# A change to a kernel

A Trainium2 kernel in Tile. Each change is traced through the code before it is run; then its result is given, and at the end why.

## The inputs

From the reference program:

~~~python
D_MODEL = 1024
BATCH = 1
SEQ = 1024
DEPTH = 2
N_A = max(1, DEPTH // 2)
N_B = DEPTH - N_A
D_CONV = D_MODEL
CONV_K = 3
N_HEADS = 16
HEAD_DIM = D_MODEL // N_HEADS
D_ATTN = N_HEADS * HEAD_DIM
Q_BLOCK = 128
EPS = 1e-6
kernel_name = "yoco_shortconv_stickbreaking_adaln"
_drawn_inputs = setup_inputs
def setup_inputs(seed: int = 0) -> dict:
    key = jax.random.key(seed)
    ks = jax.random.split(key, 20)
    D = D_MODEL
    nrm = lambda k, shape, s: jax.random.normal(k, shape, jnp.float32) * s
    return {
        "x": nrm(ks[0], (BATCH, SEQ, D), 1.0),
        "c": nrm(ks[1], (BATCH, D), 1.0),
        "a_mod_w": nrm(ks[2], (N_A, D, 3 * D), 0.02),
        "a_mod_b": nrm(ks[3], (N_A, 3 * D), 0.01),
        "a_norm_g": 1.0 + nrm(ks[4], (N_A, D), 0.02),
        "a_w_in": nrm(ks[5], (N_A, D, 4 * D_CONV), D ** -0.5),
        "a_conv_w": nrm(ks[6], (N_A, CONV_K, D_CONV), CONV_K ** -0.5),
        "a_w_out": nrm(ks[7], (N_A, D_CONV, D), D_CONV ** -0.5),
        "kv_mod_w": nrm(ks[8], (D, 2 * D), 0.02),
        "kv_mod_b": nrm(ks[9], (2 * D,), 0.01),
        "kv_norm_g": 1.0 + nrm(ks[10], (D,), 0.02),
        "w_kv": nrm(ks[11], (D, 2 * D_ATTN), D ** -0.5),
        "b_mod_w": nrm(ks[12], (N_B, D, 3 * D), 0.02),
        "b_mod_b": nrm(ks[13], (N_B, 3 * D), 0.01),
        "b_norm_g": 1.0 + nrm(ks[14], (N_B, D), 0.02),
        "b_w_qz": nrm(ks[15], (N_B, D, 2 * D_ATTN), D ** -0.5),
        "b_w_out": nrm(ks[16], (N_B, D_ATTN, D), D_ATTN ** -0.5),
        "final_norm_g": 1.0 + nrm(ks[17], (D,), 0.02),
    }
def setup_inputs(seed=0):
    import zlib
    import numpy as np
    out = dict(_drawn_inputs(seed))
    spreads = {}
    factors = {'a_mod_b': 3.91,
     'a_norm_g': 3.72,
     'kv_mod_b': 8.0,
     'kv_norm_g': 8.0,
     'b_mod_b': 8.0,
     'b_norm_g': 8.0,
     'final_norm_g': 2.885}
    for name, (base, spread) in spreads.items():
        noise = np.random.default_rng([zlib.crc32(name.encode()), seed]).standard_normal(out[name].shape)
        drawn = base * np.exp(spread * noise) if base else spread * noise
        out[name] = __import__('jax').numpy.asarray(drawn.astype(out[name].dtype))
    for name, factor in factors.items():
        out[name] = (out[name] * factor).astype(out[name].dtype)
    return out
~~~

## The kernel

This version passes the check below.

~~~python
import math
from contextlib import ExitStack
import concourse.bass as bass
import concourse.tile as tile
from concourse import mybir
from concourse._compat import with_exitstack
from concourse.masks import make_identity, make_upper_triangular
F32 = mybir.dt.float32
F32R = mybir.dt.float32r
AF = mybir.ActivationFunctionType
ALU = mybir.AluOpType
AX = mybir.AxisListType.X
P = 128
D = 1024
T = 1024
KT = D // P
HALF = 512
NH = T // HALF
DH = 64
NPAIR = 8
EPS = 1e-6
NSFX = 5
SPILL = NPAIR - 2
EARLY = 4
WARM = (6, 6, 3)
WARM_X = 8
REST = (0, 0, 4, 0, 0, 0, 0, 0)
CHUNKS = ((0, 512), (512, 768), (768, 1024))
C_C, C_AB, C_KVB, C_BB, C_AG, C_KVG, C_BG, C_FG, C_CW = 0, 8, 32, 48, 72, 80, 88, 96, 104
@with_exitstack
def decoder_kernel(ctx, tc, vecs, xT, a_mod, kv_mod, b_mod, w_in, w_out_a, w_kv, w_qz, w_out_b, outT):
    nc = tc.nc
    PSUM = bass.MemoryType.PSUM
    const = ctx.enter_context(tc.tile_pool(name="const", bufs=1))
    wpool = ctx.enter_context(tc.tile_pool(name="wpool", bufs=1))
    xk = ctx.enter_context(tc.tile_pool(name="xk", bufs=16))
    dram = ctx.enter_context(tc.tile_pool(name="dram", bufs=1, space=bass.MemoryType.DRAM))
    psum = ctx.enter_context(tc.tile_pool(name="psum", bufs=1, space=PSUM))
    PS_BUFS = {"mm": 2, "z": 2, "tr": 2, "o": 2}
    seq = [0]
    last = {}
    def ps_tile(tag):
        return psum.tile([P, HALF], F32, name=f"ps_{tag}", tag=tag, bufs=PS_BUFS[tag])
    def ps_any():
        tags = ("mm", "z", "tr")
        seq[0] += 1
        return ps_tile(tags[seq[0] % len(tags)])
    vec = const.tile([P, 128], F32, name="vec")
    nc.sync.dma_start(vec, vecs)
    ident = const.tile([P, P], F32, name="ident")
    make_identity(nc, ident)
    floor = const.tile([P, HALF + P], F32, name="floor")
    nc.gpsimd.memset(floor[:, :HALF], 0.0)
    make_upper_triangular(nc, floor[:, HALF:])
    minus = const.tile([P, 1], F32, name="minus")
    nc.gpsimd.memset(minus, -1.0)
    cs = const.tile([P, 8], F32, name="cs")
    nc.scalar.activation(cs, vec[:, C_C:C_C + 8], AF.Sigmoid)
    nc.vector.tensor_mul(cs, cs, vec[:, C_C:C_C + 8])
    one = const.tile([P, 1], F32, name="one")
    nc.gpsimd.memset(one, 1.0)
    x1_dram = dram.tile([KT, P, T], F32, name="x1_dram")
    og_dram = [dram.tile([NPAIR, P, T], F32, name=f"og_{part}") for part in ("hi", "lo")]
    def raw_tile():
        return wpool.tile([P, KT * P], F32, name="raw", tag="raw", bufs=3)
    def sum_groups(out, src):
        n = src.shape[1] // P
        for c0 in range(0, n, 4):
            w = min(4, n - c0)
            ps = ps_tile("o")
            for i in range(w):
                nc.tensor.transpose(ps[:, i * P:(i + 1) * P], src[:, (c0 + i) * P:(c0 + i + 1) * P], ident)
            nc.vector.tensor_reduce(out[:, c0:c0 + w], ps[:, :w * P].rearrange("p (n k) -> p n k", k=P), AX, ALU.add)
            yield slice(c0, c0 + w)
    def column_sums(out, src):
        for _ in sum_groups(out, src):
            pass
    def column_totals(terms, n):
        ps = ps_tile("o")[:, :n]
        for k, (src, factor) in enumerate(terms):
            for i in range(n):
                nc.tensor.matmul(ps[:, i:i + 1], lhsT=src[:, i * P:(i + 1) * P], rhs=factor,
                                 start=(k == 0 and i == 0), stop=(k == len(terms) - 1 and i == n - 1))
        return ps
    def gemv(w, part, stage=None):
        acc = tmp.tile([P, D], F32, name="gacc", tag="gacc", bufs=1)
        width = D if stage else HALF
        for kt in range(KT):
            for c0 in range(0, D, width):
                raw = stage() if stage else tmp.tile([P, HALF], F32, name="graw", tag="graw", bufs=3)
                nc.sync.dma_start(raw, w[kt * P:(kt + 1) * P, part * D + c0:part * D + c0 + width])
                sl = slice(c0, c0 + width)
                if kt == 0:
                    nc.vector.tensor_scalar(acc[:, sl], raw, cs[:, 0:1], None, op0=ALU.mult)
                else:
                    nc.vector.scalar_tensor_tensor(acc[:, sl], raw, cs[:, kt:kt + 1], acc[:, sl],
                                                   op0=ALU.mult, op1=ALU.add)
        return acc
    def warm(src, n):
        for _ in range(n):
            nc.tensor.matmul(ps_tile("z")[:, :P], lhsT=src[:, :P], rhs=src[:, :P], start=True, stop=True)
    def mod_vec(w, part, bias_col, name, stage=None, gain_col=None):
        acc = gemv(w, part, stage)
        s = const.tile([P, 8], F32, name="gsum", tag="gsum", bufs=2)
        v = const.tile([P, 8], F32, name=name)
        b0 = bias_col + 8 * part
        for c in sum_groups(s, acc):
            nc.vector.tensor_add(v[:, c], s[:, c], vec[:, b0 + c.start:b0 + c.stop])
            if gain_col is not None:
                nc.vector.scalar_tensor_tensor(v[:, c], v[:, c], 1.0, vec[:, gain_col + c.start:gain_col + c.stop],
                                               op0=ALU.add, op1=ALU.mult)
        return v
    def split(hi, lo, full, lo_eng):
        nc.scalar.activation(hi, full, AF.Copy)
        lo_eng.tensor_tensor(lo, full, hi.bitcast(F32), op=ALU.subtract)
    def load_weights(src, gain=None, hi_tag="whi", lo_tag="wlo", pool=None, bufs=2, stage=None, shift=None):
        raw = (stage or raw_tile)()
        nc.sync.dma_start(raw, src)
        hi = (pool or wpool).tile([P, KT * P], F32R, name="whi", tag=hi_tag, bufs=bufs)
        lo = (pool or wpool).tile([P, KT * P], F32R, name="wlo", tag=lo_tag, bufs=bufs)
        if gain is None:
            terms = raw
        else:
            with tc.issue_after(last["x1"].ins):
                terms = scaled(raw, gain, shift)
        split(hi, lo, raw, nc.gpsimd)
        return terms, hi, lo
    def scaled(raw, gain, shift):
        terms = shift_terms(raw, shift)
        raw3 = raw.rearrange("p (k n) -> p k n", k=KT)
        nc.vector.tensor_tensor(raw3, raw3, gain.unsqueeze(2).broadcast_to([P, KT, P]), op=ALU.mult)
        return terms
    def shift_terms(raw, shift):
        acc = const.tile([P, P], F32, name="bacc", tag="bacc", bufs=3)
        nc.vector.tensor_scalar(acc, raw[:, 0:P], shift[:, 0:1], None, op0=ALU.mult)
        for kt in range(1, KT):
            nc.vector.scalar_tensor_tensor(
                acc, raw[:, kt * P:(kt + 1) * P], shift[:, kt:kt + 1], acc, op0=ALU.mult, op1=ALU.add)
        return acc
    def shift_bias(acc, tag):
        bias = const.tile([P, 1], F32, name="bias", tag="bias", bufs=8)
        ps = ps_tile(tag)
        nc.tensor.transpose(ps[:, :P], acc, ident)
        nc.vector.tensor_reduce(bias, ps[:, :P], AX, ALU.add)
        return bias
    def linear(ps, w, ah, al, sl, kts=range(KT)):
        hi, lo = w
        for kt in kts:
            wh, wl = hi[:, kt * P:(kt + 1) * P], lo[:, kt * P:(kt + 1) * P]
            nc.tensor.matmul(ps, lhsT=wh, rhs=ah[kt][:, sl], start=(kt == kts[0]), stop=False)
            nc.tensor.matmul(ps, lhsT=wh, rhs=al[kt][:, sl], start=False, stop=False)
            nc.tensor.matmul(ps, lhsT=wl, rhs=ah[kt][:, sl], start=False, stop=(kt == kts[-1]))
    def rms_columns(ssq, lo_t=0, hi_t=T, more=None, total=None):
        n = (hi_t - lo_t) // P
        v = const.tile([P, 8], F32, name="rv", tag="rv", bufs=2)[:, :n]
        y = const.tile([P, 8], F32, name="ry", tag="ry", bufs=2)[:, :n]
        t = const.tile([P, 8], F32, name="rt", tag="rt", bufs=2)[:, :n]
        if total is not None:
            pass
        elif more is None:
            column_sums(v, ssq[:, lo_t:hi_t])
            total = v
        else:
            total = column_totals([(ssq[:, lo_t:hi_t], one), (more, one)], n)
        nc.vector.tensor_scalar(v, total, 1.0 / D, EPS, op0=ALU.mult, op1=ALU.add)
        I32 = mybir.dt.int32
        nc.vector.tensor_scalar(t.bitcast(I32), v.bitcast(I32), 1, None, op0=ALU.arith_shift_right)
        nc.vector.tensor_scalar(y.bitcast(I32), t.bitcast(I32), -1.0, float(0x5F3759DF), op0=ALU.mult, op1=ALU.add)
        for _ in range(3):
            nc.vector.tensor_mul(t, y, y)
            nc.vector.scalar_tensor_tensor(t, t, -0.5, v, op0=ALU.mult, op1=ALU.mult)
            nc.vector.scalar_tensor_tensor(y, t, 1.5, y, op0=ALU.add, op1=ALU.mult)
        return y
    def row_block(y, c0, w):
        pb = ps_tile("o")
        for i in range(w):
            nc.tensor.transpose(pb[:, i * P:(i + 1) * P], y[:, c0 + i:c0 + i + 1].broadcast_to([P, P]), ident)
        return pb[:, :w * P]
    def rms_rows(y, rbc, lo_t=0, hi_t=T):
        n = (hi_t - lo_t) // P
        for c0 in range(0, n, 4):
            w = min(4, n - c0)
            nc.vector.tensor_copy(rbc[:, lo_t + c0 * P:lo_t + (c0 + w) * P], row_block(y, c0, w))
    def rms_scale(ssq, rbc, lo_t=0, hi_t=T):
        rms_rows(rms_columns(ssq, lo_t, hi_t), rbc, lo_t, hi_t)
    def halves():
        return [slice(h * HALF, (h + 1) * HALF) for h in range(NH)]
    papw = ExitStack()
    yk = papw.enter_context(tc.tile_pool(name="yk", bufs=16))
    tmp = papw.enter_context(tc.tile_pool(name="tmpa", bufs=1))
    def stile():
        return tmp.tile([P, HALF], F32, name="s", tag="s", bufs=11)
    rbc_a = const.tile([P, T], F32, name="rbc", tag="rbc", bufs=1)
    def ytile():
        return xk.tile([P, T], F32, name="stage", tag="xk")
    M_B, M_C, M_U, M_Z = 0, 1, 2, 3
    def gain_half(c, out):
        acc = tmp.tile([P, HALF], F32, name="hacc", tag="graw", bufs=3)
        cols = slice(D + c * HALF, D + (c + 1) * HALF)
        for kt in range(0, KT, 2):
            raw = ytile()
            nc.sync.dma_start(raw.rearrange("p (k n) -> p k n", k=2),
                              a_mod[kt * P:(kt + 2) * P, cols].rearrange("(k p) n -> p k n", p=P))
            for k, sl in enumerate(halves()):
                if kt + k == 0:
                    nc.vector.tensor_scalar(acc, raw[:, sl], cs[:, 0:1], None, op0=ALU.mult)
                else:
                    nc.vector.scalar_tensor_tensor(acc, raw[:, sl], cs[:, kt + k:kt + k + 1], acc,
                                                   op0=ALU.mult, op1=ALU.add)
            if c == 0 and kt // 2 < len(WARM):
                warm(raw, WARM[kt // 2])
            if kt + 2 < KT:
                yield
        column_sums(out, acc)
        b0 = C_AB + KT + 4 * c
        nc.vector.tensor_add(out, out, vec[:, b0:b0 + 4])
        nc.vector.scalar_tensor_tensor(out, out, 1.0, vec[:, C_AG + 4 * c:C_AG + 4 * c + 4], op0=ALU.add, op1=ALU.mult)
        yield
    gain_a = [const.tile([P, 4], F32, name=f"gain_a{c}") for c in range(2)]
    for _ in gain_half(0, gain_a[0]):
        pass
    rest = gain_half(1, gain_a[1])
    first = {M_C: load_weights(w_in[M_C * KT], stage=ytile)}
    xh, xl = [], []
    ssq = ps_tile("o")[:, :KT]
    for kt in range(KT):
        xr = ytile()
        nc.sync.dma_start(xr, xT[kt * P:(kt + 1) * P, :])
        if kt == 0:
            warm(xr, WARM_X)
        h = yk.tile([P, T], F32R, name="xh", tag="yk")
        l = yk.tile([P, T], F32R, name="xl", tag="yk")
        for sl in halves() if kt < 2 else (slice(0, T),):
            g = gain_a[kt // 4][:, kt % 4:kt % 4 + 1]
            nc.scalar.activation(h[:, sl], xr[:, sl], AF.Copy, scale=g)
            nc.vector.scalar_tensor_tensor(l[:, sl], xr[:, sl], g, h[:, sl].bitcast(F32), op0=ALU.mult, op1=ALU.subtract)
        xh.append(h)
        xl.append(l)
        if kt == 0:
            first[M_U] = load_weights(w_in[M_U * KT], stage=ytile)
        nc.scalar.activation(xr, xr, AF.Square)
        with tc.high_priority():
            for i in range(KT):
                nc.tensor.matmul(ssq[:, i:i + 1], lhsT=xr[:, i * P:(i + 1) * P], rhs=one,
                                 start=(kt == 0 and i == 0), stop=(kt == KT - 1 and i == KT - 1))
        if kt == 3:
            raw_b = ytile()
            nc.sync.dma_start(raw_b, w_in[M_B * KT])
        for _ in range(REST[kt]):
            next(rest)
        if kt == 3:
            hi_b, lo_b = (tmp.tile([P, 2 + T], F32R, name="wb", tag="v", bufs=2)[:, :T] for _ in range(2))
            split(hi_b, lo_b, raw_b, nc.gpsimd)
            first[M_B] = raw_b, hi_b, lo_b
    def lin(w):
        out = []
        for sl in halves():
            ps = ps_any()
            linear(ps, w, xh, xl, sl)
            out.append(ps)
        return out
    for m in (M_C, M_U):
        pss = lin(first[m][1:])
        first[m] = first[m][0], [stile() for _ in pss]
        for s, ps in zip(first[m][1], pss):
            nc.scalar.activation(s, ps, AF.Copy)
    with tc.high_priority():
        y_a = rms_columns(None, total=ssq)
        shift_a = mod_vec(a_mod, 0, C_AB, "shift_a", ytile)
        rms_rows(y_a, rbc_a)
    first[M_B] = first[M_B][0], lin(first[M_B][1:])
    def modulated(x, gain, rms, shift, hi, lo):
        nc.vector.scalar_tensor_tensor(x, x, gain, rms, op0=ALU.mult, op1=ALU.mult)
        nc.scalar.activation(hi, x, AF.Identity, bias=shift)
        nc.vector.scalar_tensor_tensor(lo, x, shift, hi.bitcast(F32), op0=ALU.add, op1=ALU.subtract)
    nh = [xk.tile([P, T], F32R, name="nh", tag="xk") for _ in range(KT)]
    nl = [xk.tile([P, T], F32R, name="nl", tag="xk") for _ in range(KT)]
    with tc.high_priority():
        for sl in halves():
            for kt in range(KT):
                x = stile()
                nc.sync.dma_start(x, xT[kt * P:(kt + 1) * P, sl])
                modulated(x, gain_a[kt // 4][:, kt % 4:kt % 4 + 1], rbc_a[:, sl], shift_a[:, kt:kt + 1],
                          nh[kt][:, sl], nl[kt][:, sl])
    PARTS = [("gate_a", a_mod, 2, C_AB, None), ("shift_kv", kv_mod, 0, C_KVB, None),
             ("gain_kv", kv_mod, 1, C_KVB, C_KVG), ("shift_b", b_mod, 0, C_BB, None),
             ("gain_b", b_mod, 1, C_BB, C_BG), ("gate_b", b_mod, 2, C_BB, None)]
    mods = {}
    def late(m):
        if m in first:
            raw, pss = first[m]
        else:
            w = load_weights(w_in[m * KT])
            raw, pss = w[0], lin(w[1:])
        out = []
        bias = shift_bias(shift_terms(raw, shift_a), "o")
        for sl, ps in zip(halves(), pss):
            s = ps if m in (M_C, M_U) else stile()
            nc.vector.tensor_mul(s, ps, rbc_a[:, sl])
            nc.scalar.activation(s, s, AF.Identity, bias=bias)
            out.append(s)
        return out
    def proj(m, j):
        if j == 0:
            return late(m)
        w = load_weights(w_in[m * KT + j])[1:]
        out = []
        for sl in halves():
            ps = ps_any()
            linear(ps, w, nh, nl, sl)
            out.append(ps)
        return out
    yh, yl = [], []
    for j in range(KT):
        def cw(i):
            c0 = C_CW + i * KT + j
            return vec[:, c0:c0 + 1]
        v = tmp.tile([P, 2 + T], F32, name="v", tag="v", bufs=2)
        nc.vector.memset(v[:, 0:2], 0.0)
        yh_j = yk.tile([P, T], F32R, name="yh", tag="yk")
        yl_j = yk.tile([P, T], F32R, name="yl", tag="yk")
        sc = proj(M_C, j)
        if j > 0:
            for h, ps in enumerate(sc):
                sc[h] = stile()
                nc.scalar.activation(sc[h], ps, AF.Copy)
        su = proj(M_U, j)
        if j == 0:
            ready = proj(M_B, 0), proj(M_Z, 0)
        cvs = []
        for h in range(NH):
            o = h * HALF
            nc.vector.tensor_mul(v[:, 2 + o:2 + o + HALF], su[h], sc[h])
            cv = stile()
            nc.scalar.activation(cv, v[:, 2 + o:2 + o + HALF], AF.Copy, scale=cw(2))
            nc.vector.scalar_tensor_tensor(cv, v[:, 1 + o:1 + o + HALF], cw(1), cv, op0=ALU.mult, op1=ALU.add)
            nc.vector.scalar_tensor_tensor(cv, v[:, o:o + HALF], cw(0), cv, op0=ALU.mult, op1=ALU.add)
            cvs.append(cv)
        sb = ready[0] if j == 0 else proj(M_B, j)
        for h in range(NH):
            nc.vector.tensor_mul(cvs[h], sb[h], cvs[h])
        sz = ready[1] if j == 0 else proj(M_Z, j)
        for h, sl in enumerate(halves()):
            sg = stile()
            nc.scalar.activation(sg, sz[h], AF.Sigmoid)
            nc.vector.tensor_mul(sg, sz[h], sg)
            nc.gpsimd.tensor_tensor(sg, sg, cvs[h], op=ALU.mult)
            split(yh_j[:, sl], yl_j[:, sl], sg, nc.gpsimd)
        yh.append(yh_j)
        yl.append(yl_j)
        if 2 <= j < 2 + len(PARTS):
            name, w, part, bcol, gcol = PARTS[j - 2]
            mods[name] = mod_vec(w, part, bcol, name, gain_col=gcol)
    x1h = [xk.tile([P, T], F32R, name="x1h", tag="xk") for _ in range(KT)]
    x1l = [xk.tile([P, T], F32R, name="x1l", tag="xk") for _ in range(KT)]
    for sl in halves():
        ssq1 = tmp.tile([P, HALF], F32, name="ssq1", tag="graw", bufs=3)
        xs = []
        for j in range(KT):
            w = load_weights(w_out_a[j])[1:]
            xr = stile()
            xs.append(xr)
            nc.sync.dma_start(xr, xT[j * P:(j + 1) * P, sl])
            ps = ps_any()
            linear(ps, w, yh, yl, sl)
            nc.vector.scalar_tensor_tensor(xr, ps, mods["gate_a"][:, j:j + 1], xr, op0=ALU.mult, op1=ALU.add)
            nc.sync.dma_start(x1_dram[j, :, sl], xr)
            if j == 0:
                nc.scalar.activation(ssq1, xr, AF.Square)
            else:
                sq = tmp.tile([P, HALF], F32, name="sq1", tag="graw", bufs=3)
                nc.scalar.activation(sq, xr, AF.Square)
                if j < KT - 1:
                    nc.vector.tensor_add(ssq1, ssq1, sq)
        with tc.high_priority():
            scale = row_block(rms_columns(ssq1, 0, HALF, sq), 0, 4)
            for kt, x in enumerate(xs):
                nc.vector.tensor_mul(x, x, scale)
                nc.scalar.activation(x1h[kt][:, sl], x, AF.Copy)
                last["x1"] = nc.vector.tensor_tensor(x1l[kt][:, sl], x, x1h[kt][:, sl].bitcast(F32), op=ALU.subtract)
        if sl.start == 0:
            def first_raw(raw, w, m):
                nc.sync.dma_start(raw, w)
                return raw, scaled(raw, mods["gain_" + m], mods["shift_" + m])
            firsts = [
                first_raw(tmp.tile([P, D], F32, name="raw1", tag="gacc", bufs=1), w_kv[0], "kv"),
                first_raw(tmp.tile([P, 2 + T], F32, name="raw1", tag="v", bufs=2)[:, :T], w_qz[0], "b"),
                first_raw(raw_tile(), w_kv[NPAIR], "kv")]
    def parts(raw, pool=wpool, tags=("whi", "wlo"), bufs=2):
        hi, lo = (pool.tile([P, KT * P], F32R, name=n, tag=t, bufs=bufs) for n, t in zip(("whi", "wlo"), tags))
        split(hi, lo, raw, nc.gpsimd)
        return hi, lo
    first_w = [parts(raw) for raw, _ in firsts[:2]]
    papw.close()
    att = ctx.enter_context(tc.tile_pool(name="att", bufs=1, reuse_waits="tile"))
    sfx = [att.tile([P, T + 1], F32, name=f"sfx{i}") for i in range(NSFX)]
    for t in sfx:
        nc.vector.memset(t[:, T:], 1.0)
    nrow = [0]
    vt = att.tile([P, 1 + HALF], F32, name="vt")
    def next_sfx():
        nrow[0] += 1
        return sfx[nrow[0] % NSFX]
    def prepared(src, gain, shift):
        terms, hi, lo = load_weights(src, gain, shift=shift)
        return with_bias((hi, lo), terms)
    def with_bias(w, terms):
        bias = []
        def late():
            if not bias:
                bias.append(shift_bias(terms, "mm"))
            return bias[0]
        return w, late
    def projected(w, sl, ps_get=lambda: ps_tile("mm")):
        ps = ps_get()
        linear(ps, w, x1h, x1l, sl)
        return ps
    def half(a):
        return slice(a * DH, (a + 1) * DH)
    def project_qkv(p):
        def qk_tile(name):
            return att.tile([P, T], F32R, name=name, tag="qk", bufs=10)
        def move(dst, src):
            nc.sync.dma_start(dst.bitcast(F32), src.bitcast(F32))
        def evacuate(src, bias, hi, lo):
            bias = bias()
            nc.scalar.activation(hi, src, AF.Identity, bias=bias)
            nc.vector.scalar_tensor_tensor(lo, src, bias, hi.bitcast(F32), op0=ALU.add, op1=ALU.subtract)
        A, B = half(0), half(1)
        kl = [qk_tile("kl") for _ in range(2)]
        kh = [qk_tile("kh") for _ in range(2)]
        def keys(sl, t, bias):
            evacuate(t, bias, kh[0][:, sl], kl[0][:, sl])
            for k in (kh, kl):
                move(k[1][A, sl], k[0][B, sl])
                move(k[1][B, sl], k[0][B, sl])
                move(k[0][B, sl], k[0][A, sl])
        qq = [qk_tile("qq") for _ in range(2)]
        def queries(sl, t, bias):
            ql = att.tile([P, HALF], F32, name="ql", tag="pt", bufs=2).bitcast(F32R)
            evacuate(t, bias, qq[0][:, sl], ql)
            move(qq[1][B, sl], qq[0][B, sl])
            move(qq[1][A, sl], ql[B])
            move(qq[0][B, sl], ql[A])
        vv = []
        def values(sl, src, bias):
            if sl.start == 0:
                nc.gpsimd.memset(vt[:, :1], 0.0)
            else:
                nc.gpsimd.tensor_copy(vt[:, :1], vt[:, HALF:])
            nc.scalar.activation(vt[:, 1:], src, AF.Identity, bias=bias())
            t = att.tile([P, HALF], F32, name="dv", tag="pt", bufs=2)
            nc.gpsimd.tensor_tensor(t, vt[:, :HALF], vt[:, 1:], op=ALU.subtract)
            ps = ps_tile("tr")
            for i in range(4):
                nc.tensor.transpose(ps[:, i * P:(i + 1) * P], t[:, i * P:(i + 1) * P], ident)
            v = att.tile([P, 4, 4, DH], F32R, name="vv", tag="vv", bufs=4)
            src = ps.rearrange("p (b a d) -> p b a d", b=4, a=2)
            nc.scalar.activation(v[:, :, 0::3, :], src, AF.Copy)
            nc.vector.tensor_tensor(v[:, :, 1:3, :], src, v[:, :, 0::3, :].bitcast(F32), op=ALU.subtract)
            vv.append(v)
        if p == 0:
            first_w.append(parts(firsts[2][0], att, ("vv", "vv"), 4))
            (kw, kb), (qw, qb), (vw, vb) = (with_bias(w, terms) for w, (_, terms) in zip(first_w, firsts))
            for sl in halves():
                keys(sl, projected(kw, sl, ps_any), kb)
                queries(sl, projected(qw, sl, ps_any), qb)
                values(sl, projected(vw, sl, ps_any), vb)
        else:
            kw, kb = prepared(w_kv[p], mods["gain_kv"], mods["shift_kv"])
            for sl in halves():
                keys(sl, projected(kw, sl), kb)
            qw, qb = prepared(w_qz[p], mods["gain_b"], mods["shift_b"])
            for sl in halves():
                queries(sl, projected(qw, sl), qb)
            vw, vb = prepared(w_kv[NPAIR + p], mods["gain_kv"], mods["shift_kv"])
            for sl in halves():
                values(sl, projected(vw, sl), vb)
        return [(kh[a], kl[a], qq[a]) for a in range(2)], vv
    SC = 1.0 / math.sqrt(DH)
    def attention(p, heads, vv):
        o = att.tile([P, T], F32, name="o", tag="o", bufs=2)
        for a in range(2):
            kh, kl, qq = heads[a]
            own, oth = half(a), half(1 - a)
            for g in range(4):
                if g % 2 == 0:
                    ops = ps_tile("o")
                ocol = (g % 2) * 2 * P
                first = True
                sf = [next_sfx() for _ in range(2)]
                for c in reversed(range(g // 2 + 1)):
                    c0 = c * HALF
                    rows = []
                    for r in range(2):
                        i = 2 * g + r
                        n = (i + 1) * P
                        w = min(HALF, n - c0)
                        qs = slice(i * P, (i + 1) * P)
                        zps = ps_tile("z")
                        nc.tensor.matmul(zps[:, :w], lhsT=qq[:, qs], rhs=kh[:, c0:c0 + w], start=True, stop=False)
                        nc.tensor.matmul(zps[:, :w], lhsT=qq[:, qs], rhs=kl[:, c0:c0 + w], start=False, stop=True)
                        s0 = T - n + c0
                        om = sf[r][:, s0:s0 + w]
                        nc.scalar.activation(om, zps[:, :w], AF.Sigmoid, scale=-SC)
                        rev = om[:, ::-1]
                        z0 = HALF + P - w if s0 + w == T else 0
                        nc.vector.tensor_tensor_scan(rev, rev, floor[:, z0:z0 + w][:, ::-1], sf[r][:, s0 + w:s0 + w + 1],
                                                     op0=ALU.mult, op1=ALU.max)
                        rows.append(om)
                    for jp in reversed(range(2 * c, min(2 * c + 2, g + 1))):
                        last = jp == g
                        w = 384 if last else 512
                        tp = ps_tile("tr")
                        blocks = [(2 * jp, 0), (2 * jp, 1)] + ([(2 * jp + 1, 1)] if last else [(2 * jp + 1, 0), (2 * jp + 1, 1)])
                        for s, (jb, r) in enumerate(blocks):
                            nc.tensor.transpose(tp[:, s * P:(s + 1) * P], rows[r][:, jb * P - c0:(jb + 1) * P - c0], ident)
                        ah = att.tile([P, HALF], F32R, name="ah", tag="ah", bufs=2)
                        al = att.tile([P, HALF], F32R, name="al", tag="al", bufs=2)
                        nc.scalar.activation(ah[:, :w], tp[:, :w], AF.Identity, bias=minus)
                        nc.vector.scalar_tensor_tensor(al[:, :w], tp[:, :w], -1.0, ah[:, :w].bitcast(F32),
                                                       op0=ALU.add, op1=ALU.subtract)
                        for jj in range(2):
                            jb = 2 * jp + jj
                            vs = vv[jb // 4][:, jb % 4, 2 * a:2 * a + 2, :].rearrange("p a d -> p (a d)")
                            if last and jj == 1:
                                rs, cols = slice(2 * P, 3 * P), slice(ocol + P, ocol + 2 * P)
                            else:
                                rs, cols = slice(jj * 2 * P, (jj + 1) * 2 * P), slice(ocol, ocol + 2 * P)
                            end = jp == 0 and jj == 1
                            nc.tensor.matmul(ops[:, cols], lhsT=vs, rhs=ah[:, rs], start=first, stop=False)
                            nc.tensor.matmul(ops[:, cols], lhsT=vs, rhs=al[:, rs], start=False, stop=end)
                            first = False
                if g % 2 == 1:
                    sl = slice((g // 2) * HALF, (g // 2 + 1) * HALF)
                    nc.scalar.activation(o[own, sl], ops[oth, :], AF.Copy)
                    nc.vector.tensor_add(o[own, sl], ops[own, :], o[own, sl])
        return o
    def silu_z(p):
        w, bias = prepared(w_qz[NPAIR + p], mods["gain_b"], mods["shift_b"])
        out = []
        for sl in halves():
            ps = projected(w, sl)
            t = att.tile([P, HALF], F32, name="sgb", tag="sz", bufs=3)
            nc.scalar.activation(t, ps, AF.Sigmoid, bias=bias())
            nc.vector.scalar_tensor_tensor(t, ps, bias(), t, op0=ALU.add, op1=ALU.mult)
            out.append((sl, t))
        return out
    def gate(p, o, pts):
        for sl, t in pts:
            nc.gpsimd.tensor_tensor(o[:, sl], o[:, sl], t, op=ALU.mult)
    cur = project_qkv(0)
    for p in range(NPAIR):
        o = attention(p, *cur)
        if p + 1 < NPAIR:
            sz = silu_z(p)
            gate(p, o, sz)
            if p < SPILL:
                for sl, t in sz:
                    nc.scalar.activation(t.bitcast(F32R), o[:, sl], AF.Copy)
                    nc.gpsimd.tensor_tensor(o[:, sl].bitcast(F32R), o[:, sl], t, op=ALU.subtract)
                    nc.sync.dma_start(og_dram[0][p, :, sl], t)
                    nc.sync.dma_start(og_dram[1][p, :, sl], o[:, sl])
            else:
                o_before = o
            cur = project_qkv(p + 1)
    sz = silu_z(NPAIR - 1)
    def og_split(full):
        h = xk.tile([P, T], F32R, name="oh", tag="xk")
        l = xk.tile([P, T], F32R, name="ol", tag="xk")
        split(h, l, full, nc.vector)
        oh.append(h)
        ol.append(l)
    def residual(j):
        x2 = att.tile([P, T], F32, name="x2", tag="qk", bufs=10)
        nc.sync.dma_start(x2, x1_dram[j])
        return x2
    def add_out(x2, j, sl, w, kts):
        ps = ps_any()[:, :sl.stop - sl.start]
        linear(ps, w, oh, ol, sl, kts)
        nc.vector.scalar_tensor_tensor(x2[:, sl], ps, mods["gate_b"][:, j:j + 1], x2[:, sl], op0=ALU.mult, op1=ALU.add)
    oh, ol = [], []
    ws = [load_weights(w_out_b[0])[1:]]
    for p in range(SPILL):
        for parts, src, name in ((oh, og_dram[0], "oh"), (ol, og_dram[1], "ol")):
            t = xk.tile([P, T], F32R, name=name, tag="xk")
            nc.sync.dma_start(t.bitcast(F32), src[p])
            parts.append(t)
    x2 = []
    for j in range(EARLY):
        if j > 0:
            ws.append(load_weights(w_out_b[j])[1:])
        x2.append(residual(j))
        for sl in halves():
            add_out(x2[j], j, sl, ws[j], range(SPILL))
    og_split(o_before)
    gate(NPAIR - 1, o, sz)
    og_split(o)
    last_w = {kt: load_weights(w_out_b[:, :, kt * P:(kt + 1) * P].rearrange("j p n -> p j n"))[1:]
              for kt in range(SPILL, KT)}
    ssq2 = att.tile([P, T], F32, name="ssq2", tag="o", bufs=2)
    rbc_c = const.tile([P, T], F32, name="rbc", tag="rbc", bufs=1)
    def squares(j, sl, keep=False):
        sq = None
        if j == 0:
            nc.scalar.activation(ssq2[:, sl], x2[j][:, sl], AF.Square)
        else:
            sq = att.tile([P, HALF], F32, name="sq2", tag="sz", bufs=3)[:, :sl.stop - sl.start]
            nc.scalar.activation(sq, x2[j][:, sl], AF.Square)
            if not keep:
                nc.vector.tensor_add(ssq2[:, sl], ssq2[:, sl], sq)
        nc.scalar.activation(x2[j][:, sl], x2[j][:, sl], AF.Copy, scale=vec[:, C_FG + j:C_FG + j + 1])
        return sq
    for j in range(EARLY):
        for sl in halves():
            ps = ps_any()
            k = slice(j * P, (j + 1) * P)
            for kt in range(SPILL, KT):
                hi, lo = last_w[kt]
                nc.tensor.matmul(ps, lhsT=hi[:, k], rhs=oh[kt][:, sl], start=(kt == SPILL), stop=False)
                nc.tensor.matmul(ps, lhsT=hi[:, k], rhs=ol[kt][:, sl], start=False, stop=False)
                nc.tensor.matmul(ps, lhsT=lo[:, k], rhs=oh[kt][:, sl], start=False, stop=(kt == KT - 1))
            nc.vector.scalar_tensor_tensor(x2[j][:, sl], ps, mods["gate_b"][:, j:j + 1], x2[j][:, sl],
                                           op0=ALU.mult, op1=ALU.add)
            squares(j, sl)
    def finish(sl):
        rms_scale(ssq2, rbc_c, sl.start, sl.stop)
        for j in range(KT):
            eng = nc.vector if j % 3 == 2 else nc.gpsimd
            eng.tensor_tensor(x2[j][:, sl], x2[j][:, sl], rbc_c[:, sl], op=ALU.mult)
            nc.sync.dma_start(outT[j * P:(j + 1) * P, sl], x2[j][:, sl])
    def finish_last(sl, sq):
        w = sl.stop - sl.start
        scale = row_block(rms_columns(ssq2, sl.start, sl.stop, sq), 0, w // P)
        for j in range(0, KT, 2):
            out = att.tile([P, 2, w], F32, name="out", tag=("ah", "al")[j // 2 % 2], bufs=2)
            for i in range(2):
                nc.vector.tensor_tensor(out[:, i], x2[j + i][:, sl], scale, op=ALU.mult)
            nc.sync.dma_start(outT[j * P:(j + 2) * P, sl].rearrange("(j p) t -> p j t", p=P), out)
    ws = {}
    for c, (a, b) in enumerate(CHUNKS):
        sl = slice(a, b)
        for j in range(EARLY, KT):
            if c == 0:
                ws[j] = load_weights(w_out_b[j], None, "vv", "vv", att, 4)[1:] if j >= KT - 2 else load_weights(w_out_b[j])[1:]
                x2.append(residual(j))
            add_out(x2[j], j, sl, ws[j], range(KT))
            sq = squares(j, sl, c == len(CHUNKS) - 1 and j == KT - 1)
        if c < len(CHUNKS) - 1:
            finish(sl)
        else:
            finish_last(sl, sq)
def kernel(**inputs):
    import numpy as np
    import concourse.bacc as bacc
    from concourse.bass_utils import run_bass_kernel_spmd
    g = {k: np.asarray(v) for k, v in inputs.items()}
    def cols(v):
        return v.reshape(-1, P).T
    def tiles(w):
        n = w.shape[1]
        return np.ascontiguousarray(w.reshape(KT, P, n // P, P).transpose(2, 1, 0, 3)).reshape(n // P, P, KT * P)
    vecs = np.concatenate([
        cols(g["c"]), cols(g["a_mod_b"]), cols(g["kv_mod_b"]), cols(g["b_mod_b"]), cols(g["a_norm_g"]),
        cols(g["kv_norm_g"]), cols(g["b_norm_g"]), cols(g["final_norm_g"]), cols(g["a_conv_w"]),
    ], axis=1)
    arrays = {
        "vecs": np.ascontiguousarray(vecs),
        "xT": np.ascontiguousarray(g["x"][0].T),
        "a_mod": np.ascontiguousarray(g["a_mod_w"][0]),
        "kv_mod": np.ascontiguousarray(g["kv_mod_w"]),
        "b_mod": np.ascontiguousarray(g["b_mod_w"][0]),
        "w_in": tiles(g["a_w_in"][0]),
        "w_out_a": tiles(g["a_w_out"][0]),
        "w_kv": tiles(g["w_kv"]),
        "w_qz": tiles(g["b_w_qz"][0]),
        "w_out_b": tiles(g["b_w_out"][0]),
    }
    nc = bacc.Bacc("TRN2", target_bir_lowering=False, num_devices=1)
    args = [nc.dram_tensor(k, a.shape, mybir.dt.from_np(a.dtype), kind="ExternalInput").ap()
            for k, a in arrays.items()]
    out = nc.dram_tensor("outT", (D, T), F32, kind="ExternalOutput").ap()
    with tile.TileContext(nc, schedule_with_timeline_sim=True) as tc:
        decoder_kernel(tc, *args, out)
    r = run_bass_kernel_spmd(nc, [arrays], core_ids=[0])
    return np.ascontiguousarray(r.results[0]["outT"].T)[None]
~~~

## The check

Each version is built for the chip and then run in the instruction-level simulator with its race detector on. The run must end, and the outputs must be finite and agree with the reference within bounds. A version can fail by a data race, a semaphore race, a deadlock, NaN or inf, wrong values, a read of memory that it has not written, or a refusal by the build. The simulator fills memory that was never written with NaN and refuses most reads of bytes that still belong to an earlier tile. Tile gives a tile its slot at its first write; tiles of one tag take their slots in the order in which the code first writes them, while other ready work may be reordered; a deadlock over slots is found when the kernel is built.

## Change 1, to the kernel above

~~~diff
--- before.py
+++ after.py
@@ -174,7 +174,7 @@
     def row_block(y, c0, w):
         pb = ps_tile("o")
         for i in range(w):
-            nc.tensor.transpose(pb[:, i * P:(i + 1) * P], y[:, c0 + i:c0 + i + 1].broadcast_to([P, P]), ident)
+            last["pe"] = nc.tensor.transpose(pb[:, i * P:(i + 1) * P], y[:, c0 + i:c0 + i + 1].broadcast_to([P, P]), ident)
         return pb[:, :w * P]
     def rms_rows(y, rbc, lo_t=0, hi_t=T):
         n = (hi_t - lo_t) // P
@@ -268,20 +268,24 @@
         y_a = rms_columns(None, total=ssq)
         shift_a = mod_vec(a_mod, 0, C_AB, "shift_a", ytile)
         rms_rows(y_a, rbc_a)
+    spread = last["pe"]
     first[M_B] = first[M_B][0], lin(first[M_B][1:])
     def modulated(x, gain, rms, shift, hi, lo):
         nc.vector.scalar_tensor_tensor(x, x, gain, rms, op0=ALU.mult, op1=ALU.mult)
         nc.scalar.activation(hi, x, AF.Identity, bias=shift)
-        nc.vector.scalar_tensor_tensor(lo, x, shift, hi.bitcast(F32), op0=ALU.add, op1=ALU.subtract)
+        last["row"] = nc.vector.scalar_tensor_tensor(lo, x, shift, hi.bitcast(F32), op0=ALU.add, op1=ALU.subtract)
     nh = [xk.tile([P, T], F32R, name="nh", tag="xk") for _ in range(KT)]
     nl = [xk.tile([P, T], F32R, name="nl", tag="xk") for _ in range(KT)]
     with tc.high_priority():
         for sl in halves():
             for kt in range(KT):
                 x = stile()
-                nc.sync.dma_start(x, xT[kt * P:(kt + 1) * P, sl])
+                last["load"] = nc.sync.dma_start(x, xT[kt * P:(kt + 1) * P, sl])
                 modulated(x, gain_a[kt // 4][:, kt % 4:kt % 4 + 1], rbc_a[:, sl], shift_a[:, kt:kt + 1],
                           nh[kt][:, sl], nl[kt][:, sl])
+            if sl.start == 0:
+                first_rows = last["row"]
+    last_rows, last_load = last["row"], last["load"]
     PARTS = [("gate_a", a_mod, 2, C_AB, None), ("shift_kv", kv_mod, 0, C_KVB, None),
              ("gain_kv", kv_mod, 1, C_KVB, C_KVG), ("shift_b", b_mod, 0, C_BB, None),
              ("gain_b", b_mod, 1, C_BB, C_BG), ("gate_b", b_mod, 2, C_BB, None)]
@@ -291,12 +295,15 @@
             raw, pss = first[m]
         else:
             w = load_weights(w_in[m * KT])
-            raw, pss = w[0], lin(w[1:])
+            with tc.issue_after(spread.ins):
+                raw, pss = w[0], lin(w[1:])
         out = []
-        bias = shift_bias(shift_terms(raw, shift_a), "o")
+        with tc.issue_after(last_rows.ins):
+            bias = shift_bias(shift_terms(raw, shift_a), "o")
         for sl, ps in zip(halves(), pss):
             s = ps if m in (M_C, M_U) else stile()
-            nc.vector.tensor_mul(s, ps, rbc_a[:, sl])
+            with tc.issue_after(first_rows.ins):
+                nc.vector.tensor_mul(s, ps, rbc_a[:, sl])
             nc.scalar.activation(s, s, AF.Identity, bias=bias)
             out.append(s)
         return out
@@ -350,7 +357,8 @@
         yl.append(yl_j)
         if 2 <= j < 2 + len(PARTS):
             name, w, part, bcol, gcol = PARTS[j - 2]
-            mods[name] = mod_vec(w, part, bcol, name, gain_col=gcol)
+            with tc.issue_after(last_load.ins), tc.issue_after(last_rows.ins):
+                mods[name] = mod_vec(w, part, bcol, name, gain_col=gcol)
     x1h = [xk.tile([P, T], F32R, name="x1h", tag="xk") for _ in range(KT)]
     x1l = [xk.tile([P, T], F32R, name="x1l", tag="xk") for _ in range(KT)]
     for sl in halves():
~~~

### Trace

1. The hunks, in order.
 - `row_block`: stores the handle of each transpose in `last["pe"]`; the PSUM tag "o" tile, shapes and operands are unchanged.
 - After `rms_rows(y_a, rbc_a)`: `spread = last["pe"]`. In `modulated`, the DVE write of `lo` is stored in `last["row"]`. In the loop over halves, the load of `x` is stored in `last["load"]`. `first_rows` is taken after half 0; `last_rows` and `last_load` after half 1. The tiles concerned are `nh`, `nl` (pool `xk`, tag "xk", 16 slots) and `stile()` (tag "s", 11 slots).
 - `late`: `lin` for M_Z goes behind `spread` (PE); `shift_bias(shift_terms(raw, shift_a), "o")` goes behind `last_rows` (DVE); `tensor_mul(s, ps, rbc_a[:, sl])` goes behind `first_rows` (DVE).
 - `mod_vec` in the j loop goes behind `last_load` (SP queue) and `last_rows` (DVE).

2. Names. `last = {}` is made at the top of `decoder_kernel`, and `row_block` and `modulated` assign a key, not the name, so the closure holds. `attention` has a local `last = jp == g`; it calls neither helper, so nothing there reads the dictionary. `last["pe"]` is set when `rms_rows(y_a, rbc_a)` calls `row_block` with w = 4 twice, before `spread` reads it. `first_rows` is set on the trip with `sl.start == 0`, before `late` is first called. Names close.

3. Edge from `spread`. Only M_Z takes the `else` branch, because M_C, M_U and M_B are in `first`. Its `lin` matmuls then queue on PE behind the last transpose of `rms_rows`. Does that transpose need anything from M_Z? It needs `y_a`, `ident` and an "o" PSUM slot. `y_a` comes from `ssq`, fed by the x loop; M_Z feeds none of that. The other "o" tiles before it belong to `mod_vec(a_mod, 0, ...)`, read by DVE reduces. No cycle through this edge.

4. Edge from `first_rows` on `tensor_mul(s, ps, rbc_a[:, sl])`. `first_rows` is the DVE write of `nl[7][:, 0:512]`. It needs `x`, `hi`, `shift_a`, and a slot for `nl[7]`. Who holds the "xk" slots at that point? This is followed in the next step, since the same tiles matter for `last_rows`.

5. Tiles of tag "xk" before `nh`. `ytile()` is `xk.tile([P, T], F32, name="stage", tag="xk")`. Users: `gain_half` raws (DVE reads, some warm matmuls), the raws of `load_weights(..., stage=ytile)` for M_C and M_U, the eight `xr`, `raw_b`, and the eight raws of `mod_vec(a_mod, 0, C_AB, "shift_a", ytile)`. The `gain_half`, `xr` and `mod_vec` tiles have all their accessors before `nh` in the code, so their slots come free.
 The other three do not. In `load_weights` with `gain is None`, `terms = raw`, which is returned; `first[m][0]` therefore remains the staged tile itself. `first[M_B] = raw_b, hi_b, lo_b` keeps `raw_b`. `late` unpacks `raw, pss = first[m]` and calls `shift_terms(raw, shift_a)`, which reads `raw[:, 0:P]` and then `raw[:, kt * P:(kt + 1) * P]` for kt 1 to 7. A tile is released only after all its accessors, so three "xk" slots stay held until these DVE reads.

6. Slots for `nh` and `nl`. There are KT = 8 of each, 16 tiles in all, on a tag with `bufs=16`. All are first written in half 0: the loop writes `nh[kt][:, sl]` and `nl[kt][:, sl]` for kt = 0..7. None of them can be released before the j ≥ 1 projections, where `linear(ps, w, nh, nl, sl)` reads them. Hand run with three slots held: 13 are available.
 - kt = 0: `nh[0]`, `nl[0]`, slots used 2.
 - kt = 3: 8 used.
 - kt = 5: 12 used.
 - kt = 6: `nh[6]` takes the 13th; `nl[6]` finds none.
 So `nl[6]`, `nh[7]` and `nl[7]` each need one of the slots of the M_C raw, the M_U raw and `raw_b`. Before the change this resolves: `shift_terms` needs only `raw`, `shift_a` and a "bacc" buffer (3 buffers), so it can run on DVE as soon as `shift_a` exists, and the three slots come free.

7. What the change does to those reads. `shift_terms` issues `nc.vector.tensor_scalar(acc, raw[:, 0:P], ...)` and seven `nc.vector.scalar_tensor_tensor`. All are on DVE, the engine of `last_rows`, and all are traced inside `with tc.issue_after(last_rows.ins):`, since the argument is evaluated in the block. So each must come after `last_rows` on DVE. `last_rows` is the write of `nl[7][:, 512:1024]`.
 Does `last_rows` precede or follow the need for the slots? `nl[7]` is the sixteenth tile and must already have its slot. The chain is: `last_rows` → slot of `nl[7]` → release of one of the three raws → its `shift_terms` reads → after `last_rows`. That is a closed cycle.

8. Could anything open the cycle? Is any of the three raws not in "xk"? `first = {M_C: load_weights(w_in[M_C * KT], stage=ytile)}`, `first[M_U] = load_weights(w_in[M_U * KT], stage=ytile)` and `raw_b = ytile()` are all in it. Even a single one held would leave 15 slots for 16 tiles. Could a `nh` tile be freed earlier? Their readers are the projections of j ≥ 1, which read all of `nh` and `nl` through kt = 7, so even the first accumulation cannot end without `nl[7]`, and those reads follow in later PE work. Could `nh` share a slot with its reader? No; the pool is fixed at 16.
 Does the kind of edge matter? A NoSync edge still fixes order on the DVE queue: `shift_terms` stays behind `last_rows`, which needs the slot of `nl[7]`. So a scheduler that refuses to place `nl[6]`'s write cannot go on.

9. The remaining places. The `first_rows` edge on `tensor_mul` is stuck behind the same point, since `first_rows` also needs `nl[7]`. Taken alone it would have to be weighed for "s" slots: M_C and M_U hold four of the 11 stiles, leaving seven for `x`, which are reused as rows finish; that one closes. The `mod_vec` edges behind `last_load` and `last_rows` come at j ≥ 2, long after both in the code, with "graw" and "gacc" buffers unrelated to the rows; they add no cycle. No added line changes an operand or a value, so no shape or engine rule is touched.

10. Weighing. Steps 5 to 8 give a slot deadlock certain on every schedule: 16 row tiles need 16 slots, three are held by raws whose last reads are ordered behind the last row. It is met when the kernel is built, before any data is computed. No other fault was found. The forecast is a deadlock over the "xk" slots.

Verdict before the run: it deadlocks (chance of passing: 3 in 100).

### Result

The version deadlocked.

~~~text
DeadlockException: Deadlock detected!
Tile nl_580 (needed by I-616, InstTensorScalarPtr from kernel.py::276) is waiting for a slot of tag 'xk' of pool 'xk' (bufs=16); all of that tag's slots are held by nh_566, nh_567, nh_568, nh_569, nh_570, nh_571, nh_572, nl_574, nl_575, nl_576, nl_577, nl_578, nl_579, stage_156, stage_187, stage_274.
Tile v_1074 (needed by I-1075, InstMemset from kernel.py::326) is waiting for a slot of tag 'v' (without tag= or offset=, a tile's tag is its name) of pool 'tmpa' (bufs=2); all of that tag's slots are held by v_662, v_818.
Tile graw_1340 (needed by I-1341, InstDMACopy from kernel.py::91) is waiting for a slot of tag 'graw' (without tag= or offset=, a tile's tag is its name) of pool 'tmpa' (bufs=3); all of that tag's slots are held by graw_1331, graw_1334, graw_1337.
Tile whi_950 (needed by I-952, InstActivation from kernel.py::114) is waiting for a slot of tag 'whi' (without tag= or offset=, a tile's tag is its name) of pool 'wpool' (bufs=2); all of that tag's slots are held by whi_824, whi_884.
Tile raw_1078 (needed by I-1079, InstDMACopy from kernel.py::118) is waiting for a slot of tag 'raw' (without tag= or offset=, a tile's tag is its name) of pool 'wpool' (bufs=3); all of that tag's slots are held by raw_1006, raw_719, raw_948.
Tile ps_tr_888 (needed by I-889, InstMatmult from kernel.py::150) is waiting for a slot of tag 'tr' of pool 'psum' (bufs=2); all of that tag's slots are held by ps_tr_516, ps_tr_750.
Tile ps_mm_913 (needed by I-914, InstMatmult from kernel.py::150) is waiting for a slot of tag 'mm' of pool 'psum' (bufs=2); all of that tag's slots are held by ps_mm_541, ps_mm_828.
If the tiles on a line above must be live at the same time, raise bufs= for their tag or give some of them another tag.
  line 691, in kernel: with tile.TileContext(nc, schedule_with_timeline_sim=True) as tc:
~~~

## Trying a fix

Steps 6 and 7 found it: `nl_580` is `nl[6]`, and the "xk" slots are held by seven `nh`, six `nl` and the raws `stage_156`, `stage_187`, `stage_274`. The `shift_terms` reads must precede the rows; only `shift_bias` can stay behind `last_rows`.

~~~diff
--- before.py
+++ after.py
@@ -299,6 +299,7 @@
                 raw, pss = w[0], lin(w[1:])
         out = []
+        terms = shift_terms(raw, shift_a)
         with tc.issue_after(last_rows.ins):
-            bias = shift_bias(shift_terms(raw, shift_a), "o")
+            bias = shift_bias(terms, "o")
         for sl, ps in zip(halves(), pss):
             s = ps if m in (M_C, M_U) else stile()
~~~

The three staged raws are read with no edge to the rows, and three "bacc" buffers take those sums, so 16 slots serve 16 row tiles. The reduces behind `last_rows` may hold both "o" slots, but the rows need no new "o" tile. The fourth "bacc" buffer needs only the M_C transpose. The edges at `first_rows`, `spread` and `mod_vec` delay no reader of an "xk" tile. The remaining risk is a slot wait the first deadlock hid. Chance of passing: 90 in 100.

The patched version passed the check.

The run confirms that the slot cycle is gone with the DVE reduce of `shift_bias` still behind `last_rows`; the version was not run on a chip. The patch cures the fault, giving up the order of the sums behind the rows. "must precede the rows" is too strict: 13 row tiles find slots without those of the staged raws, and only the first writes of `nl[6]`, `nh[7]` and `nl[7]` wait for these reads. "only `shift_bias` can stay" is false for M_Z, whose raw has tag "raw": its sums hold no slot that the rows need. "The fourth "bacc" buffer" is the fourth tile; there are three buffers.

## Why change 1 failed

A slot returns only after all of its tile's accessors, and an ordering edge counts among the things that those accessors wait for. The builder found the cycle while ordering. Before the change the reads in `shift_terms` stood behind no row: they needed `raw`, `shift_a` and a "bacc" buffer, so the staged raws could give their slots to the last row tiles.

On a chip. The build stops while the instructions are being ordered, so no program exists and nothing reaches a chip.

The trace in hindsight. Steps 5 to 8 decided it, and step 6's hand run stops at the tile that the message names. One sentence of step 3 is false, without effect on the forecast: the earlier "o" tiles are not only those of `mod_vec(a_mod, 0, ...)`, since `ssq` and the `column_sums` of `gain_half` also take that tag; DVE reads them too. The result answers step 8's question whether the kind of edge matters: the builder refuses the order. The judgement of step 3 on the `spread` edge and of step 9 on the `first_rows` and `mod_vec` edges, that they add no cycle, agrees with the run, since the patched version keeps them and passes.

To carry over. When an ordering edge puts a tile's last reader behind a later instruction, list the tiles of that tag which must get slots before that instruction and cannot be released before it, add those still held by the delayed reader, and compare with `bufs`.
